# A change to a kernel

A Trainium2 kernel in raw Bass. Each change is traced through the code before it is run; then its result is given, and at the end why.

## The inputs

From the reference program:

~~~python
D_MODEL = 2048
BATCH = 1
SEQ = 256
DEPTH = 2
N_MIXERS = 3
EPS = 1e-6
Q_BLOCK = 128
MLSTM_HEADS = 8
MLSTM_DV = D_MODEL // MLSTM_HEADS
MLSTM_DQK = MLSTM_DV // 2
MLSTM_CHUNK = 128
MLSTM_CONV = 3
MLSTM_QK_CH = 2 * MLSTM_HEADS * MLSTM_DQK
MLSTM_COLS = MLSTM_QK_CH + 2 * MLSTM_HEADS * MLSTM_DV + 4 * MLSTM_HEADS
MLA_HEADS = D_MODEL // 128
MLA_NOPE = 128
MLA_ROPE = 64
MLA_DV = 128
MLA_KV_RANK = 512
ROPE_BASE = 10000.0
MLA_COLS = MLA_HEADS * (MLA_NOPE + MLA_ROPE) + MLA_KV_RANK + MLA_ROPE
DIL_GROUPS = ((128, 1), (512, 4), (2048, 16))
DIL_HEADS = D_MODEL // 256
DIL_DH = 128
DIL_COLS = len(DIL_GROUPS) * 3 * DIL_HEADS * DIL_DH
N_EXPERTS = 16
N_GROUPS = 4
EXPERTS_PER_GROUP = N_EXPERTS // N_GROUPS
TOP_K = 2
D_EXPERT = D_MODEL // 4
kernel_name = "hybrid_mlstm_mla_dilated_moe_encoder"
~~~

The reference program's inputs, by name, type and shape:

~~~text
x: float32 [1, 256, 2048]
norm_mix: float32 [2, 2048]
norm_ffn: float32 [2, 2048]
a_w_in: float32 [1, 2048, 6176]
a_conv_w: float32 [1, 3, 2048]
a_gate_b: float32 [1, 32]
a_out_norm: float32 [1, 2048]
a_w_out: float32 [1, 2048, 2048]
b_w_in: float32 [1, 2048, 3648]
b_kv_norm: float32 [1, 512]
b_w_ukv: float32 [1, 512, 4096]
b_q_norm: float32 [1, 192]
b_k_norm: float32 [1, 192]
b_w_out: float32 [1, 2048, 2048]
c_w_in: float32 [0, 2048, 9216]
c_q_norm: float32 [0, 3, 128]
c_k_norm: float32 [0, 3, 128]
c_w_out: float32 [0, 1024, 2048]
router_w: float32 [2048, 16]
router_b: float32 [16]
moe_w_gate: float32 [2, 16, 2048, 512]
moe_w_up: float32 [2, 16, 2048, 512]
moe_w_down: float32 [2, 16, 512, 2048]
~~~

## The kernel

This version passes the check below. Parts that the changes do not touch are left out, as marked.

~~~python
import concourse.bass as bass
from concourse import mybir
from contextlib import ExitStack
P = 128
D = 2048
SEQ = 256
NT = SEQ // P
DC = D // P
EPS = 1e-6
UNIT_K = 4
UNIT_C = 512
RING = 8
# ... lines 13 to 27 left out
N_EXP = 16
N_GRP = 4
PER_GRP = N_EXP // N_GRP
F = 512
FC = F // P
PAIRS = N_EXP // 2
SLOTS = 64
EXTRA = SEQ // SLOTS - 1
OVER_PAIRS = EXTRA * (N_EXP // 2)
PAIR_UNITS = 24
LAYER_PAIRS = PAIRS + OVER_PAIRS
# ... lines 39 to 54 left out
V_ALL = 132
U_QK = 0
U_V = U_QK + 16
U_O = U_V + 16
U_AOUT = U_O + 16
# ... lines 60 to 65 stand in the diff
U_MOE1 = U_BOUT + 16
PAIR_Q = 2 * DQ_B
# ... lines 68 to 73 stand in the diff
        elif u < U_CKV:
            s = (u - U_MOE0) % WIDE
        elif u < U_MOE1:
            s = (u - U_CKV) % RING
# ... lines 78 to 84 stand in the diff
PLACE, TURN = places()
S_CKV = U_MOE0
S_PAIRS = S_CKV + 4
S_BOUT = S_PAIRS + 5 * (HEADS_B // 2)
S_ALL = S_BOUT + 16
# ... lines 90 to 95 left out
OVER_DVE = (("sel_ready", 1), ("xg_ready", 4), ("a_ready", 2), ("sct_ready", 1), ("x_added", 8), ("y_low", 4))
# ... lines 97 to 102 left out
class Chain:
    def __init__(self, eng, sem, base=0):
        self.eng, self.sem, self.base, self.n = eng, sem, base, 0
    def __call__(self, ins):
        self.n += 1
        ins.then_inc(self.sem, 1)
        self.eng.wait_ge(self.sem, self.base + self.n)
def trunk(nc, w, out):
# ... lines 111 to 117 left out
    with ctx:
# ... lines 119 to 121 left out
        def sem(name):
            if name not in sems:
                sems[name] = ctx.enter_context(nc.semaphore(name))
            return sems[name]
# ... lines 126 to 128 left out
        def at(name, offset, shape, dt=f32):
            return nc.alloc_sbuf_tensor_at(name, shape, dt, offset=offset)
        def sb(name, shape, dt=f32):
# ... lines 132 to 136 left out
            return at(name, offset, shape, dt)
        X = sb("X", [P, NT, D])
        XN = sb("XN", [P, NT, D])
        XTH = sb("XTH", [P, DC, SEQ], f32r)
        over_at = top[0]
        XTL = sb("XTL", [P, DC, SEQ], f32r)
# ... lines 143 to 154 stand in the diff
        VFF = sb("VFF", [P, 2, DC])
        RB = sb("RB", [P, N_EXP])
        SSQ = sb("SSQ", [P, 8])
        FLAG = sb("FLAG", [P, 2], i32)
        SM = sb("SM", [P, 2, 8])
# ... lines 160 to 165 left out
        SSB = sb("SSB", [P, NT, D // UNIT_C])
        PS = ctx.enter_context(nc.psum_tensor("PS", [P, 8, 512], f32))
# ... lines 168 to 171 left out
        area_at = top[0]
        AREA = sb("AREA", [P, AREA_W])
        WGP = [at(f"WG_{n}", area_at + 4 * a, [P, DC, P], f32r) for n, a in (("hi", 4096), ("lo", 6144))]
        WKRP = [at(f"WKR_{n}", area_at + 4 * a, [P, DC, ROPE], f32r) for n, a in (("hi", 10680), ("lo", 11704))]
        CKH = at("CKH", area_at + 4 * 11704, [P, RC, SEQ], f32r)
        CKL = at("CKL", area_at + 4 * 12728, [P, RC, SEQ], f32r)
        def carve(whole, limit, sizes):
            at_, views = 0, {}
            for name, shape in sizes:
# ... lines 181 to 183 left out
                v = whole[:, at_:at_ + n]
# ... lines 185 to 192 left out
        XNF = XN[:, :, :].rearrange("p t d -> p (t d)")
        a_ = carve(AREA, AREA_W, [
            ("QKT", (DC, SEQ)), ("VA", (NT, HEADS_A, VW)), ("R", (SEQ,)), ("COLT", (8, ROW)), ("MP", (8,)),
            ("RSEL", (2, 2 * SEQ)), ("KW", (2, P)), ("CS", (2, VW)), ("Z", (2, SEQ)),
            ("NS", (4, VW)), ("DEN", (8,)), ("DT", (2, SEQ)), ("OGS", (NT, UNIT_C))])
        a_["WG"] = a_["RSEL"][:, 0, :].rearrange("p (c n) -> p c n", c=DC)
        a_["T"] = a_["OGS"]
        HTH = at("HTH", area_at, [P, DC, SEQ], f32r)
        HTL = at("HTL", area_at + 4 * DC * SEQ, [P, NT, HEADS_A // 2, 2 * VW], f32r)
        RS = [at(f"RS_{n}", area_at + 4 * (8808 + SEQ * 2 * n), [P, 2 * SEQ], f32r) for n in range(2)]
        XT0 = at("XT0", over_at, [P, DC, SEQ])
# ... lines 204 to 206 left out
        b_ = carve(AREA, 11704, [
            ("OT", (DC, SEQ)), ("KVP", (2 * NT, UNIT_C)), ("QP", (NT, PAIR_Q)), ("QG", (DQ_B,)), ("KG", (DQ_B,)),
            ("KR", (NT, ROPE)), ("KRT", (NT, ROPE)), ("KRR", (NT, ROPE)), ("SS", (8,)), ("RT", (8,)), ("RN", (8,)),
            ("HB", (3072,))])
        b_.update(carve(AREA, DC * SEQ, [("CKV", (NT, RANK)), ("FREE", (DC, ROPE)), ("T", (2, 512)), ("JUNK", (RANK,))]))
        b_["WKR"] = AREA[:, 9656:10680].rearrange("p (c n) -> p c n", c=DC)
# ... lines 213 to 220 left out
        SQ = XNF[:, 3072:4096]
        m_ = carve(AREA, 9392, [
            ("XT", (DC, SEQ)), ("SEL", (2, P)), ("SELG", (2, P)), ("XG", (DC, P)), ("SIG", (F,)), ("A", (F,)),
            ("AT", (FC, P)), ("GP", (NT, 2)), ("GS", (1,)),
            ("SC", (NT, N_EXP)), ("SR", (NT, N_EXP)), ("MK", (NT, N_EXP)), ("GATE", (NT, N_EXP)),
# ... lines 226 to 231 stand in the diff
        def head_slots(v, g, cols):
            return v[:, :, :].rearrange("p (y s) n -> p s y n", y=2)[:, 2 * g:2 * g + 2, :, cols]
        def pair_slots(v):
            return v.rearrange("p (s y n) -> p s y n", s=2, y=2)
        rows_ = carve(AREA, AREA_W, [("ROWS", (P,)), ("ROWS2", (P,))])
        ROWS, ROWS2 = rows_["ROWS"], rows_["ROWS2"][0:16, :]
        def hb(p, at, shape):
# ... lines 239 to 241 left out
            v = HB[p][:, at:at + n]
# ... lines 243 to 256 left out
        def vec(at, n=1):
            return VEC[:, ds(at, n)]
        def vec4(at):
            return VEC[:, at:at + 4].unsqueeze(2).broadcast_to([P, 4, P])
        def ps4(bank):
            return PS[:, bank, :].rearrange("p (a b) -> p a b", a=4)
        def unit_arrived(eng, u, i=0):
            eng.wait_ge(sem(f"unit_loaded_{PLACE[u]}"), 16 * TURN[u] + 16 * (PAIR_UNITS // WIDE) * i)
# ... lines 265 to 274 stand in the diff
            return PAIR_Q if S_PAIRS <= s < S_BOUT and (s - S_PAIRS) % 5 < 4 else UNIT_C
        block = ctx.enter_context(nc.Block())
# ... lines 277 to 291 stand in the diff
            def matrix(base, view, blocks, first_col):
                def body(i):
                    for n in range(8):
                        c = first_col + UNIT_C * (2 * i + n // 4)
                        unit(base + n, view[n % 4][:, :, ds(c, UNIT_C)], i)
                if base == 0:
                    body(0)
                    small_loads()
                    base, first_col, blocks = base + 8, first_col + 2 * UNIT_C, blocks - 2
                if blocks == 2:
                    body(0)
                else:
                    with sp.Fori(0, blocks // 2) as i:
                        body(i)
            def k_view(m):
                return m.rearrange("(q k p) c -> q p k c", p=P, k=UNIT_K)
# ... lines 308 to 337 stand in the diff
                sp.dma_start(CON[:, C_TRI:C_ALL], w["consts"][:, C_TRI:C_ALL]).then_inc(sem("tables_loaded"), 16)
                sp.dma_start(RW[:, :, :], w["router_w"].rearrange("(c p) n -> p c n", p=P)).then_inc(sem("router_loaded"), 16)
                sp.dma_start(RB[:, :], w["router_b"].rearrange("(a n) -> a n", a=1).broadcast_to([P, N_EXP]))\
                    .then_inc(sem("router_loaded"), 16)
                sp.wait_ge(sem("wg_zeroed"), 3)
                for d in range(2):
                    for y in range(2):
                        sp.dma_start(GBC[32 * d:32 * d + HEADS_A, y:y + 1],
                                     w["a_gate_b"][0, (2 * d + y) * HEADS_A:(2 * d + y + 1) * HEADS_A]
                                     .rearrange("(h a) -> h a", a=1)).then_inc(sem("gate_bias"), 16)
            for t in range(NT):
                sp.dma_start(X[:, t, :], w["x"][0, t * P:(t + 1) * P, :]).then_inc(sem(f"x_loaded_{t}"), 16)
# ... lines 350 to 354 left out
            for n, (b, k) in enumerate(HEAD_ORDER):
                unit(U_AOUT + n, a_out[k][:, :, ds(UNIT_C * b, UNIT_C)])
            experts(0, U_MOE0)
            b_in = k_view(w["b_w_in"][0])
            sp.dma_start(b_["WKR"], w["b_w_in"][0].rearrange("(c p) n -> p c n", p=P)[:, :, Q_COLS + RANK:])\
                .then_inc(sem("wkr_loaded"), 16)
            for n in range(4):
                unit(U_CKV + n, b_in[n][:, :, Q_COLS:Q_COLS + RANK])
            ukv = w["b_w_ukv"][0].rearrange("(k p) c -> p k c", p=P)
            for i in range(HEADS_B // 2):
                for n in range(4):
                    unit(U_PAIRS + 5 * i + n, b_in[n][:, :, i * PAIR_Q:(i + 1) * PAIR_Q])
                if i == 0:
                    sp.wait_ge(sem("x_final"), 8)
                    sp.dma_start(b_["QG"], w["b_q_norm"].broadcast_to([P, DQ_B])).then_inc(sem("qk_gains"), 16)
                    sp.dma_start(b_["KG"], w["b_k_norm"].broadcast_to([P, DQ_B])).then_inc(sem("qk_gains"), 16)
                unit(U_PAIRS + 5 * i + 4, ukv[:, :, i * UNIT_C:(i + 1) * UNIT_C])
            b_out = k_view(w["b_w_out"][0])
            for n, (b, k) in enumerate(OUT_ORDER):
                unit(U_BOUT + n, b_out[k][:, :, ds(UNIT_C * b, UNIT_C)])
            experts(1, U_MOE1)
            for d in range(4):
                sp.wait_ge(sem("x_final"), 8 + 2 * d + 2)
                cols = slice(UNIT_C * d, UNIT_C * (d + 1))
                sp.dma_start(out.rearrange("b (t p) d -> p (b t) d", p=P)[:, :, cols], X[:, :, cols]).then_inc(sem("stored"), 16)
# ... lines 380 to 387 stand in the diff
            for g in range(4):
                pool.wait_ge(sem("x0_hi"), g + 1)
                o = (slice(None), slice(4 * g, 4 * g + 4), slice(0, P))
                pool.tensor_tensor(XTL[o], XNT[:, g, :, :], XTH[o], ALU.subtract).then_inc(sem("x0_low"), 1)
# ... lines 392 to 396 left out
            for l in range(2):
# ... lines 398 to 409 left out
                flag = pool.value_load(FLAG[0:1, l:l + 1], min_val=0, max_val=1)
                wg, wu = gate_rows(l)
                wd = down_rows(l)
                with pool.If(flag > 0):
# ... lines 414 to 421 stand in the diff
                                pool.dma_start(flat(OV[n % 4]), src).then_inc(sem(f"over_loaded_{l}_{n % 4}"), 16)
        @block.tensor
        def _(pe):
            used = sem("unit_used")
# ... lines 426 to 430 left out
            def three(out, l, r, first, last):
                pe.matmul(out, l[0], r[0], start=first, stop=False)
                pe.matmul(out, l[0], r[1], start=False, stop=False)
                return pe.matmul(out, l[1], r[0], start=False, stop=last)
            def token_unit(s, banks, lhs, k0, first, last, i=0):
                pe.wait_ge(sem("lo_ready"), s + 1 + 8 * i)
                n = width(s)
                for kk in range(UNIT_K):
                    for t in range(NT):
                        part = (HI[s % 2][:, kk, 0:n], LO[PLACE[stream(s)]][:, kk, 0:n])
                        mm = three(PS[:, banks[t], 0:n], lhs(k0 + kk, t), part,
                                   first and kk == 0, last and kk == UNIT_K - 1)
                mm.then_inc(used, 1)
            def XTP(k, t):
                return XTH[:, k, t * P:(t + 1) * P], XTL[:, k, t * P:(t + 1) * P]
            def HTP(k, t):
                g, kk = divmod(k, 4)
                return HTH[:, 2 * g + kk // 2 + 8 * (kk % 2), t * P:(t + 1) * P], HTL[:, t, g, kk * P:(kk + 1) * P]
            def CKT(k, t):
                return CKH[:, k, t * P:(t + 1) * P], CKL[:, k, t * P:(t + 1) * P]
            def router_side(l, free, before):
                def turn(b):
                    for t in range(NT):
                        pe.wait_ge(sem(free), before + 2 * b + t + 1)
                        for k in range(4):
                            c = 4 * b + k
                            last = pe.transpose(PS[:, 4 + t, k * P:(k + 1) * P], X[:, t, c * P:(c + 1) * P], IDENT)
                        last.then_inc(sem("x_turned"), 1)
                def logits(b):
                    for t in range(NT):
                        pe.wait_ge(sem("x_columns"), 8 * l + 2 * b + t + 1)
                        for c in range(4 * b, 4 * b + 4):
                            last = pe.matmul(PS[:, 6 + t, 0:N_EXP], XTF[l][:, c, t * P:(t + 1) * P], RW[:, c, :],
                                             start=(c == 0), stop=(c == DC - 1))
                    return last
                return turn, logits
# ... lines 467 to 472 left out
            for n in range(8):
# ... lines 474 to 478 left out
                for k in range(4):
                    c = 4 * g + k
                    last = pe.transpose(PS[:, n, k * P:(k + 1) * P], X[:, t, c * P:(c + 1) * P], IDENT)
# ... lines 482 to 488 left out
            for b in range(4):
                for n in range(4):
# ... lines 491 to 497 left out
                    for ch in range(4):
                        if b >= 2 and n == 0:
                            pe.wait_ge(sem("qk_free"), 4 * (b - 2) + ch + 1)
                        for kk in range(UNIT_K):
                            k = UNIT_K * n + kk
# ... lines 503 to 505 left out
                    last.then_inc(used, 1)
# ... lines 507 to 532 left out
            for h in range(HEADS_A):
# ... lines 534 to 549 left out
                else:
                    pe.wait_ge(sem("v_free"), 2 * (D // UNIT_C))
# ... lines 552 to 572 left out
                if h % 2 == 0 and h:
                    for t in range(NT):
                        pe.wait_ge(sem("xn_ready"), h - 1 + t)
                        turn_tokens(XN, h // 2 - 1, t, 1 - t)
# ... lines 577 to 582 left out
            def head_unit(k):
                b, n = HEAD_ORDER[k]
                chunks_ready("h", n)
                token_unit(U_AOUT + k, OUT_BANKS[0][b], HTP, UNIT_K * n, n == 0, n == 3)
            turn, logits = router_side(0, "aout_free", 0)
# ... lines 588 to 593 left out
            for t in range(NT):
                pe.wait_ge(sem("xn_ready"), 7 + t)
                turn_tokens(XN, 3, t, 2 + t)
# ... lines 597 to 601 left out
            logits(0)
            turn(1)
            head_unit(9)
            logits(1)
# ... lines 606 to 611 left out
            logits(2)
# ... lines 613 to 615 left out
            logits(3).then_inc(sem("logits"), 1)
            def route(l):
                pe.wait_ge(sem("mask_ready"), l + 1)
                MK = m_["MK"]
# ... lines 620 to 622 left out
                pe.matmul(PS[:, 1, 2 * N_EXP:3 * N_EXP], ONES, MK[:, 0, :], start=True, stop=False)
                pe.matmul(PS[:, 1, 2 * N_EXP:3 * N_EXP], ONES, MK[:, 1, :], start=False, stop=True)\
                    .then_inc(sem("positions"), 1)
            def turn_final(g):
                for t in range(NT):
# ... lines 628 to 633 stand in the diff
                        bank = 2 + g % 2
                        if g >= 2:
                            pe.wait_ge(sem(m + "xg_ready"), 4 * j + g - 1)
                        for k in range(4):
                            c = 4 * g + k
                            for t in range(NT):
                                last = pe.matmul(PS[:, bank, k * P:(k + 1) * P], XN[:, t, c * P:(c + 1) * P],
                                                 m_["SEL"][:, t, :], start=(t == 0), stop=(t == NT - 1))
                        last.then_inc(sem(m + "gathered"), 1)
                def scatter(m, j, d, final=False):
                    pe.wait_ge(sem(m + "y_low"), 4 * j + d + 1)
                    for t in range(NT):
                        if d > 0 and final:
                            pe.wait_ge(sem("x_final"), 8 * l + 2 * d + t - 1)
                        elif d > 0:
                            pe.wait_ge(sem(m + "x_added"), 8 * j + 2 * d + t - 1)
# ... lines 650 to 671 stand in the diff
                        gather(m, j + 1)
                    pe.wait_ge(sem(m + "a_ready"), 2 * j + 2)
                    for c in range(FC):
                        last = pe.transpose(PS[:, 7, c * P:(c + 1) * P], m_["A"][:, c * P:(c + 1) * P], IDENT)
                    last.then_inc(sem(m + "a_turned"), 1)
                    for t in range(NT):
                        pe.transpose(PS[:, 6, t * P:(t + 1) * P], m_["SELG"][:, t, :], IDENT)
                    for t in range(NT):
                        last = pe.matmul(PS[:, 6, SEQ:SEQ + 2], m_["SELG"][:, t, :], m_["GP"][:, t, :],
                                         start=(t == 0), stop=(t == NT - 1))
# ... lines 682 to 697 stand in the diff
                        pe.wait_ge(sem(m + "xg_ready"), 4 * j + 8)
                    if own:
                        for d in range(4):
                            scatter(m, j, d)
                m = "m_"
                pe.wait_ge(sem("xn_ffn"), NT * (l + 1))
                gather(m, LAYER_PAIRS * l)
# ... lines 705 to 720 stand in the diff
                main(PAIRS - 2, False)
                ends = LAYER_PAIRS * l + PAIRS - 1
                with pe.If(flag > 0):
                    for d in range(4):
                        scatter(m, ends, d)
                    with pe.Fori(0, EXTRA) as q:
                        with pe.Fori(0, PAIRS) as i:
# ... lines 728 to 736 stand in the diff
                with pe.Else():
                    for d in range(4):
                        scatter(m, ends, d, True)
                        if l == 0 and d in (1, 2):
                            turn_final(d - 1)
                    pe.drain()
                    for name, per in OVER_PE:
                        pe.sem_inc(sem(m + name), per * OVER_PAIRS)
            route(0)
            experts(0, U_MOE0)
            for n in range(4):
                chunks_ready("n2", n)
                token_unit(S_CKV + n, (0, 1), XTP, UNIT_K * n, n == 0, n == 3)
# ... lines 750 to 752 left out
            for k in range(DC):
                last = three(PS[0:ROPE, 4, 0:SEQ], [v[:, k, :] for v in WKRP], (XTH[:, k, :], XTL[:, k, :]),
                             k == 0, k == DC - 1)
            last.then_inc(sem("krope_done"), 1)
            def q_unit(i, n):
                if n == 0 and i:
                    pe.wait_ge(sem("q_read"), 2 * i)
                token_unit(S_PAIRS + 5 * i + n, (6, 7), XTP, UNIT_K * n, n == 0, n == 3)
# ... lines 761 to 764 left out
            def out_unit(k):
                b, n = OUT_ORDER[k]
                pe.wait_ge(sem("ot_ready"), n + 1)
                token_unit(S_BOUT + k, OUT_BANKS[1][b], XTP, UNIT_K * n, n == 0, n == 3)
# ... lines 769 to 841 left out
            turn, logits = router_side(1, "bout_free", 0)
# ... lines 843 to 867 left out
            logits(3).then_inc(sem("logits"), 1)
# ... lines 869 to 871 left out
        def _(act):
# ... lines 873 to 875 left out
            load(ROWS[V_FFN:V_FFN + 32, :], w["norm_ffn"].rearrange("l (c p) -> (l c) p", p=P)).then_inc(sem("vectors_loaded"), 16)
# ... lines 877 to 879 left out
            def high(s):
# ... lines 881 to 884 left out
                act.activation(HI[s % 2][:, :, 0:n], ring[PLACE[u]][:, :, 0:n], ACT.Copy).then_inc(sem("hi_ready"), 1)
            def first_high(n):
                t, g = divmod(n, 4)
                act.wait_ge(sem("x0_tmp"), n + 1)
                act.activation(XTH[:, 4 * g:4 * g + 4, t * P:(t + 1) * P], XNT[:, n, :, :], ACT.Copy).then_inc(sem("x0_hi"), 1)
# ... lines 890 to 895 left out
            for t in range(NT):
# ... lines 897 to 899 left out
                act.activation(SQUARE, X[:, t, :], ACT.Square, accum_out=SSQ[:, t:t + 1]).then_inc(sem("squares"), 1)
# ... lines 901 to 905 left out
            for u in range(2, U_V + 4):
                high(u)
                if u == 3:
                    act.wait_ge(sem("roots_spread"), 1)
                    act.activation(RSB[:, :], PS[:, 7, 0:SEQ], ACT.Copy).then_inc(sem("roots_copied"), 1)
                if u == 4:
                    act.wait_ge(sem("wg_loaded"), 16)
                    act.wait_ge(sem("wg_zeroed"), 2)
                    for y in range(2):
                        act.activation(gate_types(WGP[0], y), a_["WG"].rearrange("p c (d y h) -> p c d y h", d=2, y=2)[:, :, :, y, :],
                                       ACT.Copy).then_inc(sem("few_hi"), 1)
# ... lines 917 to 956 left out
            def high_heads(g):
                for t in range(NT):
                    act.wait_ge(sem("xt_tmp"), 2 * g + t + 1)
                    act.activation(head_slots(HTH, g, slice(t * P, (t + 1) * P)), pair_slots(a_["T"][:, t, :]), ACT.Copy)\
                        .then_inc(sem("xt_hi"), 1)
            for h in range(HEADS_A):
                u = U_O + 2 * h
                act.wait_ge(sem("k_turned"), h + 1)
                for d in range(2):
                    last = act.activation(a_["KW"][:, d, :], PS[:, 2, d * P:(d + 1) * P], ACT.Copy,
# ... lines 967 to 974 left out
                for d in range(2):
                    last = act.activation(a_["CS"][:, d, 0:DV_A + 1], PS[:, 3 + d, 0:DV_A + 1], ACT.Copy)
# ... lines 977 to 985 left out
                for j in range(4):
                    act.wait_ge(sem("intra_done"), 4 * h + j + 1)
                    act.activation(a_["NS"][:, j, 0:DV_A + 1], PS[:, (5, 2)[j % 2], 0:DV_A + 1], ACT.Copy)\
# ... lines 989 to 997 left out
            def squares(l, free, before, b):
                for t in range(NT):
                    act.wait_ge(sem(free), before + 2 * b + t + 1)
                    xs = (slice(None), t, slice(UNIT_C * b, UNIT_C * (b + 1)))
                    act.activation(XN[xs], X[xs], ACT.Square, accum_out=SSB[:, t, b:b + 1])\
# ... lines 1003 to 1012 left out
            def final_high(g):
                for t in range(NT):
                    n = 2 * g + t
                    act.wait_ge(sem("xt_tmp"), 8 + n + 1)
                    act.activation(XTH[:, 4 * g:4 * g + 4, t * P:(t + 1) * P],
                                   b_["T4"][:, n % 4, :].rearrange("p (a b) -> p a b", a=4), ACT.Copy).then_inc(sem("xt_hi"), 1)
            def experts(l, base):
                act.wait_ge(sem("logits"), l + 1)
                act.wait_ge(sem("ffn_norm"), 2 * l + 1)
                for t in range(NT):
# ... lines 1023 to 1030 stand in the diff
                    act.activation(m_["SIG"], PS[:, 0, :], ACT.Sigmoid).then_inc(sem(m + "sig"), 1)
                    act.wait_ge(sem(m + "a_turned"), j + 1)
                    act.activation(m_["AT"], ps4(7), ACT.Copy).then_inc(sem(m + "at_ready"), 1)
                    for d in range(4):
                        if d < 3:
                            act.wait_ge(sem(m + "y_done"), 3 * j + d + 1)
                        else:
                            products(24)
                        if d == 0:
                            act.wait_ge(sem(m + "sct_ready"), j + 1)
                        act.activation(YH[:, d, :], PS[:, 4 + d, :], ACT.Copy, scale=m_["GS"])\
                            .then_inc(sem(m + "y_ready"), 1)
                with act.Fori(0, PAIRS) as i:
                    pair("m_", i + LAYER_PAIRS * l, lambda n: act.wait_ge(sem("unit_used"), base - len(EARLY) + PAIR_UNITS * i + n))
                flag = act.value_load(FLAG[0:1, l:l + 1], min_val=0, max_val=1)
                with act.If(flag > 0):
                    with act.Fori(0, EXTRA) as q:
                        with act.Fori(0, PAIRS) as i:
                            j = q * PAIRS + i
                            pair("m_", j + PAIRS + LAYER_PAIRS * l,
                                 lambda n: act.wait_ge(sem(f"over_free_{l}"), 4 + PAIR_UNITS * j + n))
                with act.Else():
                    act.drain()
                    for name, per in OVER_ACT:
                        act.sem_inc(sem("m_" + name), per * OVER_PAIRS)
            experts(0, U_MOE0)
# ... lines 1057 to 1062 left out
            act.activation(WKRP[0][:, :, :], b_["WKR"], ACT.Copy).then_inc(sem("few_hi"), 1)
# ... lines 1064 to 1072 left out
            act.wait_ge(sem("unit_used"), U_CKV + 4)
            act.wait_ge(sem("ffn_norm"), 2)
            for t in range(NT):
                act.activation(b_["CKV"][:, t, :], PS[:, t, :], ACT.Copy, scale=RST[:, t:t + 1]).then_inc(sem("ckv_copied"), 1)
            high(S_PAIRS + 1)
            act.wait_ge(sem("krope_done"), 1)
            act.activation(KRX, PS[0:ROPE, 4, 0:SEQ], ACT.Copy).then_inc(sem("krope_copied"), 1)
# ... lines 1080 to 1082 left out
            for t in range(NT):
                last = act.activation(b_["KR"][:, t, :], PS[:, 4, t * ROPE:(t + 1) * ROPE], ACT.Copy, scale=RST[:, t:t + 1])
            last.then_inc(sem("krope_copied"), 1)
            high(S_PAIRS + 2)
            for t in range(NT):
                act.wait_ge(sem("ckt_tmp"), t + 1)
                act.activation(CKH[:, :, t * P:(t + 1) * P], b_["T"][:, t, :].rearrange("p (a b) -> p a b", a=4), ACT.Copy)\
                    .then_inc(sem("ckt_hi"), 1)
            def q_copy(i):
# ... lines 1092 to 1094 left out
                for t in range(NT):
                    act.activation(b_["QP"][:, t, :], PS[:, 6 + t, 0:PAIR_Q], ACT.Copy,
                                   scale=RST[:, t:t + 1]).then_inc(sem("q_read"), 1)
            def kv_copy(i):
                act.wait_ge(sem("unit_used"), U_PAIRS + 5 * i + 5)
                for t in range(NT):
                    act.activation(b_["KVP"][:, 2 * (i % 2) + t, :], PS[:, 4 + t, :], ACT.Copy).then_inc(sem("kv_read"), 1)
# ... lines 1102 to 1104 left out
            def heads_copy(i):
                for p in range(2):
                    act.wait_ge(sem("nope_turned"), 2 * i + p + 1)
                    act.activation(QKN[p], PS[:, 2 * p, :], ACT.Copy).then_inc(sem("nope_ready"), 1)
                act.wait_ge(sem("rope_turned"), i + 1)
                act.activation(QKR, PS[:, 1, :], ACT.Copy).then_inc(sem("rope_ready"), 1)
# ... lines 1111 to 1121 left out
            def o_copy(i):
                for p in range(2):
                    h = 2 * i + p
                    act.wait_ge(sem("o_done"), h + 1)
                    act.activation(b_["OT"][:, h, :], PS[:, 2 * p, 0:SEQ], ACT.Copy).then_inc(sem("o_copied"), 1)
            def out_high(g):
                act.wait_ge(sem("o_copied"), 4 * g + 4)
                act.activation(XTH[:, 4 * g:4 * g + 4, :], b_["OT"][:, 4 * g:4 * g + 4, :], ACT.Copy).then_inc(sem("ot_hi"), 1)
# ... lines 1130 to 1177 left out
        def _(dve):
# ... lines 1179 to 1406 left out
            def route(l):
                SC, SR, MK, GATE, KEY = (m_[n] for n in ("SC", "SR", "MK", "GATE", "KEY"))
                G1, G2, G3, G4, G5, G6 = (m_[f"G{n}"] for n in range(1, 7))
# ... lines 1410 to 1422 left out
                link(red(G3, G1.rearrange("p (a i) -> p a i", i=4), AX.X, ALU.add))
                link(ts(G4, G3, 1.5, None, ALU.is_lt))
                link(tt(G5, G4, SR.rearrange("p t e -> p (t e)"), ALU.mult))
                link(red(G6[:, 0:8], G5.rearrange("p (a i) -> p a i", i=4), AX.X, ALU.add))
# ... lines 1427 to 1434 left out
                link(red(G6[:, 8:16], G1[:, 0:32].rearrange("p (a i) -> p a i", i=4), AX.X, ALU.add))
# ... lines 1436 to 1440 left out
                link(red(G5[:, 0:2], GATE, AX.X, ALU.add))
# ... lines 1442 to 1445 left out
                red(G5[:, 4:5], PS[:, 1, NT * N_EXP:3 * N_EXP], AX.X, ALU.max)
# ... lines 1447 to 1450 left out
            def experts(l):
                SEL, SELG, KEY, GATE = m_["SEL"], m_["SELG"], m_["KEY"], m_["GATE"]
                def select(m, j, i, first):
                    for t in range(NT):
                        for e in range(2):
                            last = ts(SEL[:, t, SLOTS * e:SLOTS * (e + 1)], CON[:, ds(C_IOTA + first, SLOTS)],
                                      KEY[:, t, ds(2 * i + e, 1)], None, ALU.is_equal)
                    last.then_inc(sem(m + "sel_ready"), 1)
                def select_again(m, j, i, first):
                    for t in range(NT):
                        for e in range(2):
                            ts(SELG[:, t, SLOTS * e:SLOTS * (e + 1)], CON[:, ds(C_IOTA + first, SLOTS)],
                               KEY[:, t, ds(2 * i + e, 1)], None, ALU.is_equal)
                    dve.tensor_copy(m_["GP"], GATE[:, :, ds(2 * i, 2)])
                def add_block(m, j, d, counted):
                    for t in range(NT):
                        dve.wait_ge(sem(m + "scattered"), 8 * j + 2 * d + t + 1)
                        xs = X[:, t, d * UNIT_C:(d + 1) * UNIT_C]
# ... lines 1469 to 1472 left out
                def gathered(m, j):
                    for g in range(4):
                        dve.wait_ge(sem(m + "gathered"), 4 * j + g + 1)
                        tt(m_["XG"][:, 4 * g:4 * g + 4, :], ps4(2 + g % 2),
                           VFF[:, l, 4 * g:4 * g + 4].unsqueeze(2).broadcast_to([P, 4, P]), ALU.mult)\
                            .then_inc(sem(m + "xg_ready"), 1)
                def pair(m, j, following, prev, own, i, first):
                    select_again(m, j, i, first)
                    if following:
                        select(m, j + 1, i + 1, first)
                    if prev:
                        added(m, j - 1)
# ... lines 1485 to 1491 stand in the diff
                    for e in range(2):
                        dve.tensor_copy(m_["GS"][64 * e:64 * e + 64, :], PS[64 * e:64 * e + 64, 6, SEQ + e:SEQ + e + 1])
                    dve.tensor_copy(SCT[:, :], PS[:, 6, 0:SEQ]).then_inc(sem(m + "sct_ready"), 1)
                    for d in range(4):
                        dve.wait_ge(sem(m + "y_ready"), 4 * j + d + 1)
                        stt(YL[:, d, :], PS[:, 4 + d, :], m_["GS"], YH[:, d, :], ALU.mult, ALU.subtract)\
                            .then_inc(sem(m + "y_low"), 1)
                    if own:
                        added(m, j)
                m = "m_"
                first = LAYER_PAIRS * l
                dve.wait_ge(sem("gains_loaded"), 16)
                select(m, first, 0, 0)
                gathered(m, first)
                pair(m, first, True, False, False, 0, 0)
                with dve.Fori(1, PAIRS - 1) as i:
                    pair(m, i + first, True, True, False, i, 0)
                flag = dve.value_load(FLAG[0:1, l:l + 1], min_val=0, max_val=1)
                pair(m, PAIRS - 1 + first, False, True, False, PAIRS - 1, 0)
                ends = PAIRS - 1 + first
                with dve.If(flag > 0):
                    added(m, ends)
                    dve.drain().then_inc(sem(f"over_free_{l}"), 4)
                    with dve.Fori(0, EXTRA) as q:
                        with dve.Fori(0, PAIRS) as i:
                            j = q * PAIRS + i + PAIRS + LAYER_PAIRS * l
                            first = (q + 1) * SLOTS
                            select(m, j, i, first)
                            gathered(m, j)
                            pair(m, j, False, False, True, i, first)
# ... lines 1522 to 1527 left out
                with dve.Else():
# ... lines 1529 to 1538 left out
                    for name, per in OVER_DVE:
                        dve.sem_inc(sem(m + name), per * OVER_PAIRS)
# ... lines 1541 to 1738 left out
~~~

## The check

Each version is built for the chip and then run in the instruction-level simulator with its race detector on. The run must end, and the outputs must be finite and agree with the reference within bounds. A version can fail by a data race, a semaphore race, a deadlock, NaN or inf, wrong values, a read of memory that it has not written, or a refusal by the build. The simulator fills memory that was never written with NaN and refuses most reads of bytes that still belong to an earlier tile.

## Change 1, to the kernel above

~~~diff
--- before.py
+++ after.py
@@ -60,6 +60,7 @@
 U_MOE0 = U_AOUT + 16
 WIDE = RING + 4
 EARLY = range(RING, RING + 4)
+HALVES = 4
 U_CKV = U_MOE0 + PAIRS * PAIR_UNITS - len(EARLY)
 U_PAIRS = U_CKV + 4
 U_BOUT = U_PAIRS + 5 * (HEADS_B // 2)
@@ -68,6 +69,10 @@
 U_ALL = U_MOE1 + PAIRS * PAIR_UNITS - len(EARLY)
 def places():
     slots, turns, held = [], [], [0] * WIDE
+    def expert(u):
+        return U_MOE0 <= u < U_CKV or u >= U_MOE1
+    def split(u):
+        return any(end - HALVES <= u < end for end in (U_CKV, U_ALL))
     for u in range(U_ALL):
         if u < U_MOE0:
             s = u % RING
@@ -78,7 +83,8 @@
         else:
             k = (u - U_MOE1) % WIDE
             s = (k + U_MOE1 - U_CKV) % RING if k < RING else k
-        held[s] += 1
+        if not expert(u) or s % 2 == 0 or split(u):
+            held[s] += 1
         slots.append(s)
         turns.append(held[s])
     return slots, turns
@@ -143,12 +149,18 @@
         HI = [sb(f"HI{s}", [P, UNIT_K, UNIT_C], f32r) for s in range(2)]
         OV = [at(f"OV{s}", over_at + s * UNIT_K * UNIT_C * 4, [P, UNIT_K, UNIT_C]) for s in range(4)]
         HIN = OV[2:4]
+        OVER_DOUBLE = [at(f"OVD{s}", over_at + 2 * s * UNIT_K * UNIT_C * 4, [P, 2 * UNIT_K * UNIT_C]) for s in range(2)]
+        WIDE_DOUBLE = at("WIDED", over_at - 2 * UNIT_K * UNIT_C * 4, [P, 2 * UNIT_K * UNIT_C])
+        DOUBLE = {}
         ring, LO = [], []
         for s in range(RING):
             here = top[0]
+            if s % 2 == 0:
+                DOUBLE[s] = at(f"DOUBLE{s}", here, [P, 2 * UNIT_K * UNIT_C])
             ring.append(sb(f"ring{s}", [P, UNIT_K, UNIT_C]))
             LO.append(at(f"LO{s}", here, [P, UNIT_K, UNIT_C], f32r))
         ring += [at(f"WIDE{s}", over_at - (2 - s) * UNIT_K * UNIT_C * 4, [P, UNIT_K, UNIT_C]) for s in range(2)] + OV[0:2]
+        DOUBLE[RING], DOUBLE[RING + 2] = WIDE_DOUBLE, OVER_DOUBLE[0]
         CON = sb("CON", [P, C_ALL])
         VEC = sb("VEC", [P, V_ALL])
         RW = sb("RW", [P, DC, N_EXP])
@@ -226,6 +238,7 @@
             ("KEY", (NT, N_EXP)), ("G1", (NT * 4 * N_EXP,)), ("G2", (NT * 4 * N_EXP,)),
             ("G3", (NT * N_EXP,)), ("G4", (NT * N_EXP,)), ("G5", (NT * N_EXP,)), ("G6", (NT * N_EXP,))])
         EARLY_AT = [at(f"EARLY{s}", area_at + 4 * (9664 + 2048 * s), [P, UNIT_K, UNIT_C]) for s in range(2)] + HIN
+        EARLY_DOUBLE = [at("EARLYD", area_at + 4 * 9664, [P, 2 * UNIT_K * UNIT_C]), OVER_DOUBLE[1]]
         YH, YL = (at(f"Y_{n}", area_at + 4 * a, [P, 4, UNIT_C], f32r) for n, a in (("hi", 0), ("lo", 2048)))
         SCT = at("SCT", area_at + 4 * 9392, [P, SEQ], f32r)
         XTF = (XT0, m_["XT"])
@@ -265,10 +278,20 @@
         def flat(v):
             return v[:, :, :].rearrange("p k c -> p (k c)")
         def gate_rows(layer):
-            return (w[n][layer].rearrange("e (q p k) f -> e q p (k f)", p=P, k=UNIT_K)
+            return (w[n][layer].rearrange("e (q p k) f -> e q p (k f)", p=P, k=2 * UNIT_K)
                     for n in ("moe_w_gate", "moe_w_up"))
         def down_rows(layer):
-            return w["moe_w_down"][layer].rearrange("e (c p) d -> e c p d", p=P)
+            return w["moe_w_down"][layer].rearrange("e (c p k) d -> e c p (k d)", p=P, k=2)
+        def half(v, k):
+            return v[:, UNIT_K * UNIT_C * k:UNIT_K * UNIT_C * (k + 1)]
+        def expert_sources(wg, wu, wd, i):
+            for q in range(2):
+                for m in (wg, wu):
+                    for e in range(2):
+                        yield m[2 * i + e, q]
+            for c in range(2):
+                for e in range(2):
+                    yield wd[2 * i + e, c]
         def stream(s):
             return s if s < S_CKV else s - S_CKV + U_CKV
         def width(s):
@@ -277,15 +300,9 @@
         @block.sync
         def _(sp):
             used = sem("unit_used")
-            def unit(u, src, i=0, per=8):
-                base = max(b for b in (0, U_MOE0, U_CKV, U_MOE1) if b <= u)
-                wide = base in (U_MOE0, U_MOE1) and u - base >= RING
-                if wide and u - base < WIDE:
-                    sp.wait_ge(used, base)
-                    if base == U_MOE0 and PLACE[u] >= RING + 2:
-                        sp.wait_ge(sem("logits"), 1)
-                elif u >= RING:
-                    sp.wait_ge(used, u - (WIDE if wide else RING) + 1 + per * i)
+            def unit(u, src, i=0):
+                if u >= RING:
+                    sp.wait_ge(used, u - RING + 1 + 8 * i)
                 slot = ring[PLACE[u]]
                 sp.dma_start(flat(slot) if len(src.shape) == 2 else slot[:, :, 0:src.shape[-1]], src)\
                     .then_inc(sem(f"unit_loaded_{PLACE[u]}"), 16)
@@ -308,30 +325,43 @@
             def experts(layer, base):
                 wg, wu = gate_rows(layer)
                 wd = down_rows(layer)
-                def sources(i):
-                    for q in range(4):
-                        for m in (wg, wu):
-                            for e in range(2):
-                                yield m[2 * i + e, q]
-                    for c in range(FC):
-                        for e in range(2):
-                            yield wd[2 * i + e, c]
-                first = list(sources(0))
+                def double(u, src, i=0):
+                    if u - base >= WIDE:
+                        sp.wait_ge(used, u - WIDE + 2 + PAIR_UNITS * i)
+                    elif u - base >= RING:
+                        sp.wait_ge(used, base)
+                        if layer == 0 and PLACE[u] >= RING + 2:
+                            sp.wait_ge(sem("logits"), 1)
+                    else:
+                        sp.wait_ge(used, u - RING + 2)
+                    sp.dma_start(DOUBLE[PLACE[u]][:, :], src).then_inc(sem(f"unit_loaded_{PLACE[u]}"), 16)
+                first = list(expert_sources(wg, wu, wd, 0))
                 if layer == 0:
                     sp.wait_ge(sem("xt_ready"), 8)
                 else:
                     sp.wait_ge(sem("ot_ready"), 4)
+                sp.dma_start(EARLY_DOUBLE[0][:, :], first[EARLY[0] // 2]).then_inc(sem("early_loaded_0"), 16)
+                for n, src in enumerate(first):
+                    if 2 * n == EARLY[2]:
+                        sp.wait_ge(used, base)
+                        sp.dma_start(EARLY_DOUBLE[1][:, :], src).then_inc(sem("early_loaded_1"), 16)
+                    elif 2 * n not in EARLY:
+                        double(base + 2 * n - (len(EARLY) if 2 * n > EARLY[-1] else 0), src)
+                later = base - len(EARLY) + PAIR_UNITS
+                with sp.Fori(0, PAIRS - 2) as i:
+                    for n, src in enumerate(expert_sources(wg, wu, wd, i + 1)):
+                        double(later + 2 * n, src, i)
+                later += PAIR_UNITS * (PAIRS - 2)
+                last = list(expert_sources(wg, wu, wd, PAIRS - 1))
+                for n, src in enumerate(last[:-2]):
+                    double(later + 2 * n, src)
+                u = later + PAIR_UNITS - HALVES
                 for k in range(2):
-                    sp.dma_start(flat(EARLY_AT[k]), first[EARLY[k]]).then_inc(sem("early_loaded_0"), 16)
-                for n, src in enumerate(first):
-                    if n in EARLY[2:4]:
-                        sp.wait_ge(used, base)
-                        sp.dma_start(flat(EARLY_AT[n - EARLY[0]]), src).then_inc(sem("early_loaded_1"), 16)
-                    elif n not in EARLY:
-                        unit(base + n - (len(EARLY) if n > EARLY[-1] else 0), src)
-                with sp.Fori(0, PAIRS - 1) as i:
-                    for n, src in enumerate(sources(i + 1)):
-                        unit(base - len(EARLY) + PAIR_UNITS + n, src, i, PAIR_UNITS)
+                    for e in range(2):
+                        if k == 0:
+                            sp.wait_ge(used, u + 2 * e - WIDE + 2)
+                        sp.dma_start(flat(ring[PLACE[u + 2 * e + k]]), half(last[-2 + e], k))\
+                            .then_inc(sem(f"unit_loaded_{PLACE[u + 2 * e + k]}"), 16)
             def small_loads():
                 sp.dma_start(a_["WG"], w["a_w_in"][0].rearrange("(c p) n -> p c n", p=P)[:, :, QK_CH + 2 * D:])\
                     .then_inc(sem("wg_loaded"), 16)
@@ -380,8 +410,8 @@
             sp.wait_ge(sem("stored"), 16 * 4)
         @block.gpsimd
         def _(pool):
-            pool.dma_start(VFF[:, :, :].rearrange("p l (q k) -> p l q k", k=UNIT_K),
-                           w["norm_ffn"].rearrange("l (q p k) -> p l q k", p=P, k=UNIT_K)).then_inc(sem("gains_loaded"), 16)
+            pool.dma_start(VFF[:, :, :].rearrange("p l (q k) -> p l q k", k=2 * UNIT_K),
+                           w["norm_ffn"].rearrange("l (q p k) -> p l q k", p=P, k=2 * UNIT_K)).then_inc(sem("gains_loaded"), 16)
             for part in WGP:
                 pool.memset(part[:, :, :].bitcast(f32), 0.0).then_inc(sem("wg_zeroed"), 1)
             pool.memset(GBC[:, :], 0.0).then_inc(sem("wg_zeroed"), 1)
@@ -414,8 +444,8 @@
                     with pool.Fori(0, EXTRA) as q:
                         with pool.Fori(0, PAIRS) as i:
                             j = q * PAIRS + i
-                            srcs = [m[2 * i + e, k] for k in range(4) for m in (wg, wu) for e in range(2)]
-                            srcs += [wd[2 * i + e, c] for c in range(FC) for e in range(2)]
+                            whole = list(expert_sources(wg, wu, wd, i))
+                            srcs = [half(whole[2 * b + e], k) for b in range(PAIR_UNITS // 4) for k in range(2) for e in range(2)]
                             for n, src in enumerate(srcs):
                                 pool.wait_ge(sem(f"over_free_{l}"), j * PAIR_UNITS + n + 1)
                                 pool.sem_inc(sem("over_turns"), 1)
@@ -628,6 +658,8 @@
                     pe.wait_ge(sem("x_final"), 2 * g + t + 1)
                     turn_tokens(X, g, t, N2_BANKS[g] + t)
             def experts(l, base):
+                def order(n):
+                    return n // 4 * 4 + 2 * (n % 2) + n // 2 % 2
                 def gather(m, j):
                     pe.wait_ge(sem(m + "sel_ready"), j + 1)
                     for g in range(4):
@@ -650,22 +682,28 @@
                         pe.matmul(PS[:, 2 + t, :], SCT[:, t * P:(t + 1) * P], YH[:, d, :], start=True, stop=False)
                         pe.matmul(PS[:, 2 + t, :], SCT[:, t * P:(t + 1) * P], YL[:, d, :], start=False, stop=True)\
                             .then_inc(sem(m + "scattered"), 1)
-                def pair(m, j, arrived, slot, consumed, following, prev, own, uncounted=()):
+                def pair(m, j, arrived, slot, consumed, whole, following, prev, own, uncounted=()):
+                    def finished(mm, n):
+                        if not whole:
+                            mm.then_inc(consumed, 1)
+                        elif n % 2 and n not in uncounted:
+                            mm.then_inc(consumed, 2)
                     pe.wait_ge(sem(m + "xg_ready"), 4 * j + 4)
-                    for q in range(4):
+                    for q in range(2):
                         for up in range(2):
-                            for e in range(2):
-                                arrived(4 * q + 2 * up + e)
-                            for kk in range(UNIT_K):
-                                k = UNIT_K * q + kk
-                                for e in range(2):
-                                    n = 4 * q + 2 * up + e
-                                    last = pe.matmul(PS[64 * e:64 * e + 64, up, :], m_["XG"][:, k, 64 * e:64 * e + 64],
-                                                     slot(n)[:, kk, :], start=(k == 0), stop=(k == DC - 1))
-                                    if kk == UNIT_K - 1 and n not in uncounted:
-                                        last.then_inc(consumed, 1)
-                            if up == 0 and prev:
-                                scatter(m, j - 1, q)
+                            for k in range(2):
+                                units = [8 * q + 4 * up + 2 * e + k for e in range(2)]
+                                for n in units:
+                                    arrived(n)
+                                for kk in range(UNIT_K):
+                                    c = 8 * q + UNIT_K * k + kk
+                                    for e in range(2):
+                                        last = pe.matmul(PS[64 * e:64 * e + 64, up, :], m_["XG"][:, c, 64 * e:64 * e + 64],
+                                                         slot(units[e])[:, kk, :], start=(c == 0), stop=(c == DC - 1))
+                                        if kk == UNIT_K - 1:
+                                            finished(last, units[e])
+                                if k == 0 and prev:
+                                    scatter(m, j - 1, 2 * q + up)
                     if following:
                         if prev:
                             pe.wait_ge(sem(m + "x_added"), 8 * j)
@@ -682,16 +720,17 @@
                     last.then_inc(sem(m + "sel_turned"), 1)
                     pe.wait_ge(sem(m + "at_ready"), j + 1)
                     for c in range(FC):
-                        for e in range(2):
-                            arrived(16 + 2 * c + e)
+                        units = [16 + 4 * (c // 2) + 2 * e + c % 2 for e in range(2)]
+                        for n in units:
+                            arrived(n)
                         for d in range(4):
                             if c == 0 and d == 2:
                                 pe.wait_ge(sem(m + "sct_ready"), j + 1)
                             for e in range(2):
                                 last = pe.matmul(PS[64 * e:64 * e + 64, 4 + d, :], m_["AT"][:, c, 64 * e:64 * e + 64],
-                                                 slot(16 + 2 * c + e)[:, d, :], start=(c == 0), stop=(c == FC - 1))
+                                                 slot(units[e])[:, d, :], start=(c == 0), stop=(c == FC - 1))
                                 if d == 3:
-                                    last.then_inc(consumed, 1)
+                                    finished(last, units[e])
                             if c == FC - 1 and d < 3:
                                 last.then_inc(sem(m + "y_done"), 1)
                     if following:
@@ -705,16 +744,21 @@
                 def place(n):
                     return base + n - (len(EARLY) if n > EARLY[-1] else 0)
                 def first_arrived(n):
-                    if n in EARLY:
-                        pe.wait_ge(sem(f"early_loaded_{(n - EARLY[0]) // 2}"), 32 * (l + 1))
+                    if n % 2:
+                        pass
+                    elif n in EARLY:
+                        pe.wait_ge(sem(f"early_loaded_{(n - EARLY[0]) // 2}"), 16 * (l + 1))
                     else:
                         unit_arrived(pe, place(n))
                 pair(m, LAYER_PAIRS * l, first_arrived,
-                     lambda n: EARLY_AT[n - EARLY[0]] if n in EARLY else ring[PLACE[place(n)]], used, True, False, False, EARLY)
+                     lambda n: EARLY_AT[n - EARLY[0]] if n in EARLY else ring[PLACE[place(n)]], used, True, True, False, False, EARLY)
                 later = base - len(EARLY) + PAIR_UNITS
                 def main(i, following):
-                    pair(m, i + 1 + LAYER_PAIRS * l, lambda n: unit_arrived(pe, later + n, i),
-                         lambda n: ring[PLACE[later + n]], used, following, True, False)
+                    def arrived(n):
+                        if n % 2 == 0 or (not following and n >= PAIR_UNITS - HALVES):
+                            unit_arrived(pe, later + n if following else later + PAIR_UNITS * i + n, i if following else 0)
+                    pair(m, i + 1 + LAYER_PAIRS * l, arrived,
+                         lambda n: ring[PLACE[later + n]], used, True, following, True, False)
                 with pe.Fori(0, PAIRS - 2) as i:
                     main(i, True)
                 flag = pe.value_load(FLAG[0:1, l:l + 1], min_val=0, max_val=1)
@@ -728,9 +772,9 @@
                             j = q * PAIRS + i
                             gather(m, j + PAIRS + LAYER_PAIRS * l)
                             pair(m, j + PAIRS + LAYER_PAIRS * l,
-                                 lambda n: pe.wait_ge(sem(f"over_loaded_{l}_{n % 4}"),
-                                                      16 * (PAIR_UNITS // 4) * j + 16 * (n // 4 + 1)),
-                                 lambda n: OV[n % 4], sem(f"over_free_{l}"), False, False, True)
+                                 lambda n: pe.wait_ge(sem(f"over_loaded_{l}_{order(n) % 4}"),
+                                                      16 * (PAIR_UNITS // 4) * j + 16 * (order(n) // 4 + 1)),
+                                 lambda n: OV[order(n) % 4], sem(f"over_free_{l}"), False, False, False, True)
                     if l == 0:
                         turn_final(0)
                         turn_final(1)
@@ -1023,8 +1067,8 @@
                     act.activation(m_["SC"][:, t, :], PS[:, 6 + t, 0:N_EXP], ACT.Sigmoid, scale=SSQ[:, 6 + t:7 + t])\
                         .then_inc(sem("scores"), 1)
                 for t in range(NT):
-                    act.activation(XN[:, t, :].rearrange("p (q k j) -> p q k j", q=4, k=UNIT_K),
-                                   X[:, t, :].rearrange("p (q j k) -> p q k j", q=4, k=UNIT_K), ACT.Copy,
+                    act.activation(XN[:, t, :].rearrange("p (q k j) -> p q k j", q=2, k=2 * UNIT_K),
+                                   X[:, t, :].rearrange("p (q j k) -> p q k j", q=2, k=2 * UNIT_K), ACT.Copy,
                                    scale=SSQ[:, 6 + t:7 + t]).then_inc(sem("xn_ffn"), 1)
                 def pair(m, j, products):
                     products(16)
@@ -1485,7 +1529,8 @@
                     dve.wait_ge(sem(m + "sig"), j + 1)
                     tt(m_["SIG"], PS[:, 0, :], m_["SIG"], ALU.mult).then_inc(sem(m + "a_ready"), 1)
                     dve.wait_ge(sem(m + "a_ready"), 2 * j + 1)
-                    tt(m_["A"], PS[:, 1, :], m_["SIG"], ALU.mult).then_inc(sem(m + "a_ready"), 1)
+                    tt(m_["A"].rearrange("p (c k j) -> p c j k", c=2, k=2), PS[:, 1, :].rearrange("p (c j k) -> p c j k", c=2, k=2),
+                       m_["SIG"].rearrange("p (c j k) -> p c j k", c=2, k=2), ALU.mult).then_inc(sem(m + "a_ready"), 1)
                     if following:
                         gathered(m, j + 1)
                     dve.wait_ge(sem(m + "sel_turned"), j + 1)
~~~

### Trace

1. Hunks in order.
- `HALVES = 4`; in the expert phases `places()` counts a turn only on even slots or in the last 4 units of each.
- New aliases `DOUBLE`, `OVER_DOUBLE`, `WIDE_DOUBLE`, `EARLY_DOUBLE`, each `[P, 4096]` over two slots.
- `gate_rows` k=8, `down_rows` k=2, `half`, `expert_sources` (12 doubles per pair).
- `unit` loses the wide case; SP `experts` uses `double`, waiting on `unit_used`.
- `VFF` and `XN` permutations use k=8; Pool overflow sources are reordered.
- PE `pair`: new unit order, `finished`, `order`, `early_loaded` 16 per layer, `arrived`.
- DVE writes `A` permuted.

2. Constants: U_MOE0=64, U_CKV=64+192-4=252. With 16 heads, U_PAIRS=256, U_BOUT=296, U_MOE1=312, U_ALL=500. WIDE=12.

3. Aliases. `DOUBLE[s]` starts at `ring[s]` and spans 16 KiB; it covers `ring[s+1]` if `sb` adds no padding between 8 KiB tiles (the body of `sb` is left out). `WIDE_DOUBLE` at `over_at - 16384` covers WIDE0 and WIDE1. `OVER_DOUBLE[0]` covers OV0, OV1; `[1]` covers OV2, OV3 = `HIN`. EARLYD spans words 9664..13760, the same as EARLY0 and EARLY1. No new space. PE reads the bytes as `ring[...]` while the DMA writes them as `DOUBLE`; these are fixed addresses with no tile ownership.

4. Slots. Layer 0: s=(u-64)%12, so even u gives even s. Layer 1: k<8 gives (k+60)%8=(k+4)%8, parity kept; doubles land on 4,6,0,2,8,10, each followed by the odd neighbour. `DOUBLE[PLACE[u]]` has keys 0,2,4,6,8,10, all reached keys present.

5. Load counts against TURN. First pair, layer 0: n=0..3 give u=64,66,68,70; n=4 is early 0, n=5 early 1; n=6..11 give u=72..82. later=84. Loop: 6 trips of 24 units. PE waits `16*TURN[u] + 16*2*i`; each even slot takes 2 doubles per pair, so the stride holds. Last pair: later=84+144=228, doubles 228..246, then u=248: halves to 248, 250 (k=0), 249, 251 (k=1). `split` covers 248..251, each counted once, slots 4..7. Odd slot 5 gets no expert increments before, held[5]=8, so TURN[249]=9 and the semaphore goes 128 to 144. PE's `main(6, False)` waits on `84+144+n` with i=0, the static TURN. Unit 252 on slot 0 continues the count: held counts every DMA that increments that semaphore. Layer 1 splits at 496..499, k=184%12=4, slots 0..3; consistent.

6. `early_loaded_x`: one DMA per layer each, wait 16*(l+1). It matches.

7. `unit_used` total. `finished` with whole adds 2 at odd n outside EARLY: 20 in the first pair, 24 later, as before. ACT's `products(16)` waits 60+24i+16: for i=0, 76 = 64 + units 1,3,5,7,13,15 ×2, reached after all gate/up matmuls. `products(24)` gives 84 after unit 23.

8. Are the waits values the semaphore actually takes? In the expert phase it moves in steps of 2 from even 64. `double`: u-12+2+24i even; `base` even; u-8+2 even (58..64, in the +1 phase). Halves: 248-10=238, 240. After the phase, `unit` waits `u - RING + 1`: u=252 gives 245, 253 gives 246, 254 gives 247, 255 gives 248, 256 gives 249, 258 gives 251. The semaphore passes 244, 246, 248, 250, 252. The values 245, 247, 249, 251 are jumped over. Each is still met by one definite increment, all from PE matmuls, and the Trainium skill (TensorE: Matmul & The Clock Gate) says matmuls complete in program order. So the meeting instruction is unique; whether the detector objects to a value inside a +2 step is not something the Trainium skill says.

9. Order of release. PE finishes, per (q, up): k=0 units b, b+2 (no count), k=1 units b+1, b+3. The count b+2 arrives at unit b+1's last matmul, after all reads of b and b+1. `double(u)` needs u-12 and u-11 free: count u-10 arrives at unit u-11. First pair: after units 1,3,5,7 the count is 72 = places 64..71; 13 gives 74 (places 72,73). `double(84)` waits 74 for slots 8,9 = places 72,73, closed. Down: c=0 units 16,18; c=1 17,19; c=2 20,22; c=3 21,23; same pattern.

10. Post-expert reuse. Unit 252 goes to slot 0, last held by 244 (180%12=0), waits 245, met at 246 after unit 245. Unit 253, slot 1 (245): 246. Unit 254, slot 2 (246): 247, met at 248 after unit 247. Unit 256, slot 4 (248): 249, met at 250 after unit 249; 258 slot 6 (250): met at 252. All safe. The halves: k=0,e=0 waits 238 (units 236, 237, slots 4, 5); e=1 waits 240; k=1 DMAs follow on the same sequencer after those waits, so slots 5, 7 are free.

11. First doubles: u=64 overwrites slots 0,1 held by 56,57, waits 58. u=70 waits 64. Layer 1: u=312 slot 4,5; unit 304 has (304-252)%8=4, waits 306. LO aliases the ring and is read by `token_unit`, counted by the same semaphore.

12. Deadlock? SP: after u=70, waits `used>=64`, early 1, then 72 waits `logits`. PE's order needs units 0,2,1,3,...: all resident before any later wait. Double 84 needs 74, which needs places 72..75 loaded, issued earlier. In steady state double u needs u-11 done, whose group b..b+3 was issued before. No cycle.

13. Race on odd slots: PE skips `arrived` for odd n, but waited on n-1's semaphore in the k=0 step (or c even), which covers the whole double. In the last pair, n=20..23 each wait. Odd n below 20 were covered by their doubles.

14. Values, gate/up. Row d = q*1024+p*8+k. XN chunk c=8q+k8 holds `X (q j k)`; VFF index l, 8q+k. Double index 4q+2m+e gives units 8q+4up+2e+k; half k holds k8=4k..4k+3, and c=8q+4k+kk. It agrees.

15. Values, down. Row f=c2*256+p*2+k. `A` position (c k j) receives f=(c j k); chunk cc=2c2+k, partition j. Double 8+2c2+e gives unit 16+4c2+2e+k, half k is row k, 2048 wide as [4,512]. PE uses `16+4*(c//2)+2e+c%2`. `last[-2+e]` is c2=1, half k to u+2e+k. It agrees. The DVE operands are 3 free dims, one PSUM input, fp32, output contiguity permuted only.

16. Overflow path. Pool index 4b+2k+e = half(whole[2b+e],k). PE n=4b+2e+k: order = 4b+2(n%2)+(n//2%2) = 4b+2k+e. PE consumes in order k then e, +1 each, which is increasing Pool index. Consistent.

17. `scatter(j-1, 2q+up)` runs d=0..3 once each, in order, on banks 2,3, before the `x_added >= 8j` wait and `gather`. The waits inside `scatter` are unchanged.

18. Weighing. Counts, slots and layouts all close, and no fault is certain. The riskiest new access is the double DMA over an odd slot, closed by `sp.wait_ge(used, u - WIDE + 2 + ...)`. The remaining risk is the odd waits 245..251 against `then_inc(consumed, 2)`, which would show as a semaphore race, or a refusal of the +2 on a matmul. The forecast is a pass.

Verdict before the run: it passes the check (chance of passing: 66 in 100).

### Result

The version read memory that it had not written, or went out of bounds.

~~~text
RuntimeError: Attempt to read data for sbuf tensor ring0_63 (id: 20) accessed memory that's potentially conflicting with
  - DOUBLE0_62 (line 136, 
~~~

## Trying a fix

The message refuses a read through `ring0_63` of bytes last written through `DOUBLE0_62`; its line 136 is the allocation inside `at`, and the text is cut after it. Change 1 allocates `DOUBLE0` and `ring0` as separate tensors at one address. `double` stores through `DOUBLE[PLACE[u]]`, then PE reads through `ring[...]`. Step 3 of the trace saw both names but dismissed ownership. Fixed addresses do not remove it: bytes belong to the tensor that wrote them. The same slip stands at `WIDED`, at `OVD0`, and at `EARLYD` and `OVD1` against `EARLY_AT`. A repair must give writer and reader one tensor while keeping one DMA per two units. Making each unit a view of its double does so for every writer and reader at once; splitting the DMA would undo the change.

~~~diff
--- before.py
+++ after.py
@@ -148,17 +148,20 @@
         XTL = sb("XTL", [P, DC, SEQ], f32r)
         HI = [sb(f"HI{s}", [P, UNIT_K, UNIT_C], f32r) for s in range(2)]
-        OV = [at(f"OV{s}", over_at + s * UNIT_K * UNIT_C * 4, [P, UNIT_K, UNIT_C]) for s in range(4)]
+        def unit_views(v):
+            return [v[:, UNIT_K * UNIT_C * k:UNIT_K * UNIT_C * (k + 1)].rearrange("p (k c) -> p k c", k=UNIT_K)
+                    for k in range(2)]
+        OVER_DOUBLE = [at(f"OVD{s}", over_at + 2 * s * UNIT_K * UNIT_C * 4, [P, 2 * UNIT_K * UNIT_C]) for s in range(2)]
+        OV = unit_views(OVER_DOUBLE[0]) + unit_views(OVER_DOUBLE[1])
         HIN = OV[2:4]
-        OVER_DOUBLE = [at(f"OVD{s}", over_at + 2 * s * UNIT_K * UNIT_C * 4, [P, 2 * UNIT_K * UNIT_C]) for s in range(2)]
         WIDE_DOUBLE = at("WIDED", over_at - 2 * UNIT_K * UNIT_C * 4, [P, 2 * UNIT_K * UNIT_C])
         DOUBLE = {}
         ring, LO = [], []
-        for s in range(RING):
+        for s in range(0, RING, 2):
             here = top[0]
-            if s % 2 == 0:
-                DOUBLE[s] = at(f"DOUBLE{s}", here, [P, 2 * UNIT_K * UNIT_C])
-            ring.append(sb(f"ring{s}", [P, UNIT_K, UNIT_C]))
-            LO.append(at(f"LO{s}", here, [P, UNIT_K, UNIT_C], f32r))
-        ring += [at(f"WIDE{s}", over_at - (2 - s) * UNIT_K * UNIT_C * 4, [P, UNIT_K, UNIT_C]) for s in range(2)] + OV[0:2]
+            DOUBLE[s] = sb(f"DOUBLE{s}", [P, 2 * UNIT_K * UNIT_C])
+            ring += unit_views(DOUBLE[s])
+            for k in range(2):
+                LO.append(at(f"LO{s + k}", here + k * UNIT_K * UNIT_C * 4, [P, UNIT_K, UNIT_C], f32r))
+        ring += unit_views(WIDE_DOUBLE) + OV[0:2]
         DOUBLE[RING], DOUBLE[RING + 2] = WIDE_DOUBLE, OVER_DOUBLE[0]
         CON = sb("CON", [P, C_ALL])
@@ -238,6 +241,6 @@
             ("KEY", (NT, N_EXP)), ("G1", (NT * 4 * N_EXP,)), ("G2", (NT * 4 * N_EXP,)),
             ("G3", (NT * N_EXP,)), ("G4", (NT * N_EXP,)), ("G5", (NT * N_EXP,)), ("G6", (NT * N_EXP,))])
-        EARLY_AT = [at(f"EARLY{s}", area_at + 4 * (9664 + 2048 * s), [P, UNIT_K, UNIT_C]) for s in range(2)] + HIN
         EARLY_DOUBLE = [at("EARLYD", area_at + 4 * 9664, [P, 2 * UNIT_K * UNIT_C]), OVER_DOUBLE[1]]
+        EARLY_AT = unit_views(EARLY_DOUBLE[0]) + HIN
         YH, YL = (at(f"Y_{n}", area_at + 4 * a, [P, 4, UNIT_C], f32r) for n, a in (("hi", 0), ("lo", 2048)))
         SCT = at("SCT", area_at + 4 * 9392, [P, SEQ], f32r)
~~~

Doubles, single units, halves and overflow loads now write the same tensors that PE reads, so those bytes keep one owner. Addresses and the space total stay the same: four tensors of 16 KiB replace eight of 8 KiB, and `LO` keeps its offsets. `XG` in `AREA` beside `YH` shows that a write elsewhere in a large tensor is allowed. The risks are a left-out line needing a tensor rather than a view, and a count or layout fault hidden so far. Chance of passing: 75 in 100.

The patched version passed the check.

The pass confirms that one tensor per double satisfies the ownership check. DMAs and waits are unchanged, and so are addresses if `sb`, whose body is left out, adds no padding. On that reading the patch only quiets the check and gives up nothing; it was not run on a chip. The `WIDED`, `OVD` and `EARLYD` hunks were not tested alone. "single units ... now write the same tensors that PE reads" is false: ACT copies them from `ring` into `HI`, and `token_unit` reads `HI` and `LO`. "Those bytes keep one owner" is too wide as well, since `LO` is still a separate tensor over the ring's bytes.

## Why change 1 failed

The rule comes from the check's description and the message: most reads are refused when the bytes were last written under another tensor's name. Before the change the expert load wrote `flat(slot)` with `slot = ring[PLACE[u]]`, the name that PE reads. For the reported bytes only the checker objects, provided `sb`, whose body is left out, places them as the double is placed: `unit_arrived` waits for the DMA's full 16.

The trace in hindsight. Step 3 assumed "no tile ownership" for tensors from `alloc_sbuf_tensor_at`, although the check's description makes no such exception. Setting the DMA's `DOUBLE[PLACE[u]][:, :]` beside PE's unchanged `ring[PLACE[place(n)]]` shows that no write under the ring's name comes between the double load and the read. `EARLY_DOUBLE` against `EARLY_AT` has the same mismatch, likely not reached in the failing run, since the first pair reads units 0 and 2 before unit 8.

Step 18, "no fault is certain", inherits the error. Steps 4, 5, 9 and 10 hold, but step 12 is wrong that "72 waits `logits`": `PLACE[72]` is 8, below `RING + 2`, so that wait belongs to unit 74 in slot 10. Its finding of no cycle is unaffected. The other suspicion, waits at 245, 247, 249 and 251 against `then_inc(consumed, 2)`, stands unchanged in the patched version, so the simulator accepts it. Step 8 missed that the Trainium skill (Trainium Kernel Development and Optimization) says compute semaphores increment by 1; the pass settles nothing about that on the chip.

To carry over. When a change adds a second SBUF tensor over existing bytes and moves a load onto it, check that every later reader uses the name of the last writer. The simulator applies this to fixed-offset tensors too, however well the semaphores order the accesses.
